# A change to a kernel

A Trainium2 kernel in raw Bass. Each change is traced through the code before it is run; then its result is given, and at the end why.

## The inputs

From the reference program:

~~~python
D_MODEL = 1024
BATCH = 1
SEQ = 1024
DEPTH = 1
A_GROUPS = 4
A_GROUP_CH = 128
A_CHUNK = 128
A_WIDTH = A_GROUPS * A_GROUP_CH
B_HEADS = 4
B_HEAD_DIM = 128
B_CONV = 4
B_CHUNK = 64
B_WIDTH = B_HEADS * B_HEAD_DIM
C_PATTERNS = ((128, 1), (512, 4), (2048, 16))
C_GROUPS = 3
C_HEADS = 4
C_HEAD_DIM = 128
C_BLOCK = 128
C_WIDTH = C_HEADS * C_HEAD_DIM
C_QK_W = C_GROUPS * C_WIDTH
REL_BUCKETS = 32
REL_MAX_DIST = 2048
N_BRANCH = 3
BRANCH_W = 512
N_IN = 2 * A_WIDTH + 4 * B_WIDTH + 2 * B_HEADS + 2 * C_QK_W + C_WIDTH + N_BRANCH * D_MODEL
MOE_GROUPS = 4
MOE_EXPERTS_PER_GROUP = 8
MOE_EXPERTS = MOE_GROUPS * MOE_EXPERTS_PER_GROUP
MOE_TOPK = 2
MOE_FF = 512
MOE_BLOCK = 128
EPS = 1e-6
kernel_name = 'hybrid_gated_parallel_mixers_hier_moe'
~~~

The reference program's inputs, by name, type and shape:

~~~text
x: float32 [1, 1024, 1024]
norm_mix_g: float32 [1, 1024]
w_in: float32 [1, 1024, 9736]
a_ln_g: float32 [1, 512]
a_ln_b: float32 [1, 512]
a_w_s: float32 [1, 4, 128, 128]
a_b_s: float32 [1, 4, 128]
b_conv_w: float32 [1, 4, 1536]
b_a_log: float32 [1, 4]
b_dt_bias: float32 [1, 4]
b_norm_g: float32 [1, 128]
rel_bias: float32 [32, 12]
w_branch: float32 [1, 3, 512, 1024]
w_out: float32 [1, 1024, 1024]
norm_ffn_g: float32 [1, 1024]
w_group: float32 [1, 1024, 4]
w_expert: float32 [1, 1024, 32]
w1: float32 [1, 32, 1024, 512]
w3: float32 [1, 32, 1024, 512]
w2: float32 [1, 32, 512, 1024]
final_norm_g: float32 [1024]
~~~

## The kernel

This version passes the check below. Parts that the changes do not touch are left out, as marked.

~~~python
import math
from contextlib import ExitStack
import numpy as np
import concourse.bass as bass
from concourse import mybir
F32 = mybir.dt.float32
F32R = mybir.dt.float32r
I32 = mybir.dt.int32
ALU = mybir.AluOpType
ACT = mybir.ActivationFunctionType
AX = mybir.AxisListType.X
P = 128
T = 1024
D = 1024
NT = T // P
KD = D // P
EPS = 1e-6
HALF = 512
# ... lines 19 to 22 left out
X_GROUPS = ((0, 1), (1, 2), (2, 4), (4, 8))
# ... lines 24 to 46 left out
HD = 128
# ... lines 48 to 59 left out
NX = 32
# ... lines 61 to 65 left out
class Region:
    def __init__(self, nc, base):
        self.nc, self.at = nc, base
    def __call__(self, name, shape, dt=F32):
        size = 4 * int(np.prod(shape[1:]))
        t = self.nc.alloc_sbuf_tensor_at(name, list(shape), dt, offset=self.at)
        self.at += (size + 31) // 32 * 32
        return t
# ... lines 74 to 80 left out
    at = 0
    for (window, dil), cols in zip(PATTERNS, BAND_COLS):
# ... lines 83 to 99 left out
    def link(self, ins):
        ins.then_inc(self.sem, 1)
        self.n += 1
        self.eng.wait_ge(self.sem, self.n if self.i is None else self.i * self.per + self.n)
def build(nc, x, w_in_t, w_first, g_mix, a_ws_t, a_bs, a_gb, sel, relb, conv_w, b_hv, b_ng, b_masks, w_br, w_o, g_ffn, w_r, iotas, tok_ids, w_e, g_fin, out):
    ctx = ExitStack()
    with ctx:
# ... lines 107 to 114 left out
        ss = const("ss", [P, NT])
        rs = const("rs", [P, NT])
        ba = const("ba", [P, NT, 8])
        rs_t = const("rs_t", [P, NT])
# ... lines 119 to 145 left out
        END_CONST = const.at
        low = Region(nc, END_CONST)
# ... lines 148 to 165 left out
        psum = ctx.enter_context(nc.psum_tensor("psum", [P, 8 * HALF], F32))
        ps = [psum[:, b * HALF:(b + 1) * HALF] for b in range(8)]
# ... lines 168 to 172 left out
        nd = nc.dram_tensor("attention_scratch", [NH, T, 3 * (HD + 2)], F32).ap()
# ... lines 174 to 237 left out
        s_ss = sem("sums_of_squares")
        s_ms = sem("mean_squares")
        s_rt = sem("roots")
# ... lines 241 to 285 left out
        S = rb("S", [P, NH, P])
# ... lines 287 to 344 left out
        def banks4(b):
            return ps[b].rearrange("p (h n) -> p h n", h=NH)
# ... lines 347 to 379 left out
        XB_AT = rx2.at
# ... lines 381 to 415 left out
        ohb_over = Region(nc, DTMP_AT)("r_ohb_over", [P, 2 * NT, N_OVER])
        goh = rr("r_goh", [P, NT, 4])
        cand = Region(nc, rr.at)("r_cand", [P, NT, 8])
        selt = rr("r_selt", [P, 3, 4, 8])
        oh = rr("r_oh", [P, 2, NT, 8])
        assert rr.at <= TEMP_AT + 4 * (6 * NH * P + 3 * T + 2 * HALF), rr.at
# ... lines 422 to 444 left out
        s_cnt = sem("expert_counts")
# ... lines 446 to 449 left out
        FF = HD * NH
        rm = Region(nc, LATE)
# ... lines 452 to 458 left out
        e_raw = rm("e_raw", [P, 6, 4 * FF])
        e_h = rm("e_h", [P, 6, 4 * FF], F32R)
        e_l = rm("e_l", [P, 6, 4 * FF], F32R)
        xT_h = rm("xT_h", [P, KD, P], F32R)
        xT_l = rm("xT_l", [P, KD, P], F32R)
        sg = rm("sg", [P, FF])
        assert rm.at <= XB_AT, (rm.at, XB_AT)
        rm2 = Region(nc, XB_AT)
        xb = rm2("xb", [P, D])
        hid = rm2("hid", [P, FF])
# ... lines 469 to 474 stand in the diff
        opad = rq2("r_opad", [P, NX], I32)
        opadf = rq2("r_opadf", [P, NX])
        opre = rq2("r_opre", [P, 2, NX // 2 + NX])
# ... lines 478 to 482 left out
        print("RM2", rm2.at, XB_AT, rm.at, X2_AT)
        assert rm2.at <= TEMP_AT + 4 * (6 * NH * P + 3 * T + 2 * HALF) + 4 * D and rq2.at <= E_AT + 4 * 2 * 6 * 4 * FF
        h2s = nc.dram_tensor("h2_scratch", [2 * T, D], F32).ap()
        ybs = nc.dram_tensor("expert_rows", [2 * T, D], F32).ap()
        s_er = [sem(f"expert_weights_loaded{c}") for c in range(6)]
        s_eh13, s_eh2 = sem("up_weights_high"), sem("down_weights_high")
        s_el13, s_el2 = sem("up_weights_low"), sem("down_weights_low")
        s_e13 = sem("up_chunks_used")
# ... lines 491 to 497 left out
        s_xl = sem("rows_low")
        s_si = sem("silu")
        s_hd = sem("hidden")
        s_th = sem("hidden_transposed")
        s_hh2 = sem("hidden_high")
        s_hl2 = sem("hidden_low")
        s_ye = sem("expert_rows_out")
        s_ys = sem("expert_rows_stored")
        rf = Region(nc, E_AT)
        yg = rf("yg", [P, NT, 2, D])
        diag = rf("diag", [P, NT, 2, P])
        fjunk = rf("fjunk", [P, D])
        assert rf.at <= E_AT + 4 * 10 * 4 * FF
# ... lines 511 to 517 stand in the diff
        s_fx = sem("final_gain_loaded")
        s_f3 = sem("x3_made")
        s_fo = sem("output_made")
        s_out = sem("output_stored")
        block = ctx.enter_context(nc.Block())
        def mm3(out_ap, lh, ll, rh, rl, first, last):
            nc.tensor.matmul(out_ap, ll, rh, start=first, stop=False)
            nc.tensor.matmul(out_ap, lh, rl, start=False, stop=False)
            return nc.tensor.matmul(out_ap, lh, rh, start=False, stop=last)
# ... lines 527 to 536 left out
        def _(sp):
# ... lines 538 to 636 left out
            def load_chunk(b, e, c):
                src = w_e[bass.ds(e, 1), c].rearrange("a s p f -> p (a s) f")
                sp.dma_start(e_raw[:, c].rearrange("p (s f) -> p s f", s=2), src).then_inc(s_er[c], 16)
            def load_expert(b, e, chunks):
                for c in chunks:
                    sp.wait_ge(*((s_el13, b * 4 + (c - 3)) if c < 4 else (s_el2, b * 2 + (c - 5))))
# ... lines 643 to 661 left out
            sp.dma_start(gfin[:], g_fin).then_inc(s_fx, 16)
# ... lines 663 to 666 left out
            for t in FINAL:
                sp.wait_ge(s_fo, FINAL.index(t) + 1)
                sp.dma_start(out[t * P:(t + 1) * P, :], x3[:, t]).then_inc(s_out, 16)
            sp.wait_ge(s_out, 16 * NT)
        @block.gpsimd
        def _(pool):
# ... lines 673 to 699 left out
            def table(h):
# ... lines 701 to 703 left out
                for g in range(3):
                    n, end = BAND_COLS[g], BAND_ALL - BAND_AT[g]
                    for first, cols, rows_ in ((0, slice(0, n), P),) if g < 2 else ((0, slice(HD // 2, HD), HD // 2), (HD // 2, slice(0, HD // 2), HD // 2)):
                        pool.dma_start(c_tab[first:first + rows_, end - n + cols.start:end - n + cols.stop],
                                       bass.AP(tensor=frs.tensor, offset=(4 * g + h) * BIAS_LEN + at + first + cols.start,
                                               ap=[[1, rows_], [1, cols.stop - cols.start]])).then_inc(s_ctab, 16)
# ... lines 710 to 720 left out
            def rows_stored(j):
# ... lines 722 to 724 left out
                one, four, sixteen = (nd[h, :, g * (HD + 2):(g + 1) * (HD + 2)] for g in range(3))
                pool.dma_start(one[t * P:(t + 1) * P], row[:, 0]).then_inc(done, 16)
# ... lines 727 to 800 left out
            def store(b, first=False):
# ... lines 802 to 805 left out
                pool.wait_ge(s_ye, b * 2 + 2)
# ... lines 807 to 824 left out
            with pool.Fori(NX, NX + N_OVER) as b:
                with pool.If(b < nb):
# ... lines 827 to 830 left out
                    pool.wait_ge(s_ye, b * 2 + 2)
# ... lines 832 to 838 left out
        def _(act):
            junk = psum[:, 6 * HALF:8 * HALF]
            def x_squares(t):
# ... lines 842 to 844 left out
                nc.scalar.activation(junk, xs[:, t], ACT.Square, accum_out=ss[:, t:t + 1]).then_inc(s_ss0, 1)
            def x_root(n):
                act.wait_ge(s_ms0, n + 1)
                tiles = slice(*X_GROUPS[n])
                nc.scalar.activation(rs[:, tiles], ss[:, tiles], ACT.Sqrt).then_inc(s_rt0, 1)
            def w_high(c):
# ... lines 851 to 853 left out
                nc.scalar.copy(chunk_cols(w_h[:, c % 2], c), chunk_cols(wraw, c)).then_inc(s_wh, 1)
            def h_high(t):
                for q in range(2):
                    n = 2 * t + q
                    act.wait_ge(s_xt, n + 1)
                    nc.scalar.copy(hT_h[:, 4 * q:4 * q + 4, t * P:(t + 1) * P], banks4(2 + n % 4)).then_inc(s_hh, 1)
            def evacuate(n):
# ... lines 861 to 864 left out
                if c == 0:
                    nc.scalar.copy(cv[:, g, CW:2 * CW], bank[:, 0:CW])
                    nc.scalar.copy(ba[:, g], bank[:, CW:CWX]).then_inc(s_ev, 1)
                elif c < CH_VA:
                    nc.scalar.copy(cv[:, 2 * g:2 * g + 2, 0:CW], two).then_inc(s_ev, 1)
                elif c < CH_U:
                    for a in range(2):
                        t = 2 * g + a
                        ins = nc.scalar.activation(av[:, t, (c - CH_VA) * CW:(c - CH_VA + 1) * CW], two[:, a], ACT.Gelu_apprx_tanh,
                                                   accum_out=a_sum2[:, c - CH_VA, t:t + 1])
# ... lines 875 to 878 left out
                else:
# ... lines 880 to 889 left out
                    elif CH_QK <= c < CH_Z and (c - CH_QK) % 3:
                        d = 4 ** ((c - CH_QK) % 3)
                        o = stage[:, r % RING].rearrange("p (r b q) -> p b r q", r=d, b=2)[:, g % 2]
                        nc.scalar.copy(o, bank.rearrange("p (q r) -> p r q", r=d)).then_inc(s_ev, 1)
                    else:
                        nc.scalar.copy(o, bank).then_inc(s_ev, 1)
            def v_squares(t):
# ... lines 897 to 899 left out
                nc.scalar.activation(ps[6], av[:, t], ACT.Square, bias=a_sum[:, t:t + 1], accum_out=a_sq[:, t:t + 1]).then_inc(s_asq, 1)
            def conv_silu(n):
                act.wait_ge(s_bconv, n + 1)
                nc.scalar.activation(co[:, n % 2], co[:, n % 2], ACT.Silu).then_inc(s_bsilu, 1)
                if n < NQ:
# ... lines 905 to 907 left out
                    nc.scalar.activation(b_sq[:, n % 2], co[:, n % 2], ACT.Square).then_inc(s_bsq, 1)
# ... lines 909 to 924 left out
            def probs_out(j):
# ... lines 926 to 929 left out
                nc.scalar.copy(c_pt[:, j % 2, 0:n], psum[:, 4 * HALF:4 * HALF + n]).then_inc(s_pt2, 1)
# ... lines 931 to 938 left out
            def rows_out(j):
                act.wait_ge(s_pv, j + 1)
                nc.scalar.copy(c_row[:, j % 3, :, 0:HD], ps[6][:, 0:3 * HD].rearrange("p (g n) -> p g n", g=3)).then_inc(s_yc, 1)
# ... lines 942 to 944 left out
            def rows_turned(h, r):
# ... lines 946 to 948 left out
                nc.scalar.copy(c_yt[:, r * HALF:(r + 1) * HALF], ps[7]).then_inc(s_yo, 1)
# ... lines 950 to 976 left out
            for n in range(FIRST_GROUPS, N_SLOT):
# ... lines 978 to 993 left out
                if n == A_SQ_SLOT + NT:
                    act.wait_ge(s_avs, 1)
                    nc.scalar.activation(a_sq[:], a_sq[:], ACT.Sqrt).then_inc(s_art, 1)
# ... lines 997 to 1019 left out
            def r_out(i, l, u):
                act.wait_ge(s_tr, 12 * i + 2 * (l - 1) + u + 1)
                nc.scalar.copy(Ri[:, (2 * i + u) % 4], banks4(2 + u)).then_inc(s_r, 1)
            def vn_out(t):
                act.wait_ge(s_v, t + 1)
                nc.scalar.copy(vn[:, t % 2], banks4(7)).then_inc(s_vn, 1)
            def o_out(t):
# ... lines 1027 to 1029 left out
                nc.scalar.copy(o_sb[:, t % 4], banks4(7)).then_inc(s_oe, 1)
# ... lines 1031 to 1033 left out
                nc.scalar.activation(o_sq[:, t % 2], o_sb[:, t % 4], ACT.Square, scale=float(HD) ** -0.5).then_inc(s_oq, 1)
# ... lines 1035 to 1045 left out
            def y_high(br, k):
                act.wait_ge(s_yl, 16 * (br + 1))
                nc.scalar.copy(y_h[br % 2][:, k], y_raw[br % 2][:, k]).then_inc(s_yh, 1)
            def branch_high(m):
                act.wait_ge(s_br[m % 3], 16 * (m // 3 + 1))
                nc.scalar.copy(br_h[:, m % 3], br_raw[:, m % 3]).then_inc(s_bh, 1)
# ... lines 1052 to 1054 left out
            def wo_high(k):
                act.wait_ge(s_wor, 16 * (k + 1))
                nc.scalar.copy(wo_h[:, k], wo_raw[:, k]).then_inc(s_woh, 1)
            def m_high(k):
                for h in range(2):
                    tok = slice(h * HALF, (h + 1) * HALF)
                    act.wait_ge(s_mg, 2 * (2 * NB + k) + h + 1)
                    nc.scalar.copy(m_h[:, k, tok], merged[:, k, tok]).then_inc(s_mh, 1)
            def h2_out(t):
                for q in range(2):
# ... lines 1065 to 1067 left out
                    nc.scalar.copy(h2T[:, t % 2, 4 * q:4 * q + 4], banks4(q)).then_inc(s_h2, 1)
# ... lines 1069 to 1105 left out
            for m in range(3 * NB):
# ... lines 1107 to 1113 left out
                if m in WO_AT:
                    wo_high(WO_AT.index(m))
                if br == 2:
                    m_high(k)
            for t in range(NT):
# ... lines 1119 to 1123 left out
                nc.scalar.activation(junk2[:], x2[:, t], ACT.Square, accum_out=ss[:, t:t + 1]).then_inc(s_q2, 1)
                act.wait_ge(s_m2, t + 1)
                nc.scalar.activation(rs[:, t:t + 1], ss[:, t:t + 1], ACT.Sqrt).then_inc(s_r2, 1)
            h2_out(NT - 1)
            def high(b, c, peeled):
                act.wait_ge(s_er[c], b * 16 + 16)
                if not peeled:
                    if c < 4:
                        act.wait_ge(s_e13, b * 4 + (c - 3))
                    else:
                        act.wait_ge(s_e2, b * 2 + (c - 5))
                nc.scalar.copy(e_h[:, c], e_raw[:, c]).then_inc(s_eh13 if c < 4 else s_eh2, 1)
            def rows_high(b):
                for r in range(2):
                    act.wait_ge(s_tx, b * 2 + (r + 1))
                    nc.scalar.copy(xT_h[:, 4 * r:4 * r + 4], banks4(r)).then_inc(s_xh, 1)
            def silu(b):
                act.wait_ge(s_e13, b * 4 + 2)
# ... lines 1142 to 1150 stand in the diff
                for r in range(2):
                    act.wait_ge(s_e2, b * 2 + 2)
                    nc.scalar.copy(yb[:, r * HALF:(r + 1) * HALF], ps[4 + r]).then_inc(s_ye, 1)
# ... lines 1154 to 1172 stand in the diff
                silu(b)
                rows_high(b + 1)
                high(b + 1, 3, False)
                rows_out(b - 1, first)
                hidden_high(b)
                for c in range(4, 6):
                    high(b, c, False)
# ... lines 1180 to 1189 stand in the diff
            act.wait_ge(s_rd1, OVER_READ)
            nb = act.value_load(bexp[0:1, N_OVER:N_OVER + 1], min_val=NX, max_val=NX + N_OVER)
            with act.Fori(NX, NX + N_OVER) as b:
                with act.If(b < nb):
                    act.wait_ge(s_e2, b * 2)
                    for c in range(4):
                        high(b, c, False)
                    rows_high(b)
                    silu(b)
                    hidden_high(b)
                    for c in range(4, 6):
# ... lines 1201 to 1221 stand in the diff
            cd = Chain(dve, s_cd)
            def x_mean(n):
                four = slice(*X_GROUPS[n])
                dve.wait_ge(s_ss0, X_GROUPS[n][1])
                nv.tensor_scalar(ss[:, four], ss[:, four], 1.0 / D, EPS, ALU.mult, ALU.add).then_inc(s_ms0, 1)
                dve.wait_ge(s_rt0, n + 1)
                cd.link(nv.reciprocal(rs[:, four], rs[:, four]))
                cd.link(nv.scalar_tensor_tensor(rs_t[:, four], ss[:, four], -0.5, rs[:, four], ALU.mult, ALU.mult))
                cd.link(nv.tensor_tensor(rs_t[:, four], rs_t[:, four], rs[:, four], ALU.mult))
                nv.scalar_tensor_tensor(rs[:, four], rs_t[:, four], 1.5, rs[:, four], ALU.add, ALU.mult).then_inc(s_rs0, 1)
                dve.wait_ge(s_rs0, n + 1)
            def x_normalized(t):
                dve.wait_ge(s_grow, 16)
                nv.scalar_tensor_tensor(xs[:, t], xs[:, t], rs[:, t:t + 1], grow[:], ALU.mult, ALU.mult).then_inc(s_xn, 1)
            def h_low(t):
                for q in range(2):
                    n = 2 * t + q
                    o = (slice(None), slice(4 * q, 4 * q + 4), slice(t * P, (t + 1) * P))
                    dve.wait_ge(s_hh, n + 1)
                    nv.tensor_tensor(hT_l[o], banks4(2 + n % 4), hT_h[o].bitcast(F32), ALU.subtract).then_inc(s_hl, 1)
            def w_low(c):
                dve.wait_ge(s_wh, c + 1)
                nv.tensor_tensor(chunk_cols(w_l[:, c % 2], c), chunk_cols(wraw, c), chunk_cols(w_h[:, c % 2], c).bitcast(F32), ALU.subtract).then_inc(s_wl, 1)
            def bias_out():
                for b in range(2):
                    w = min(HALF, BIAS_LEN - b * HALF)
                    dve.wait_ge(s_frmm, b + 1)
                    nv.tensor_copy(c_fr[:, b * HALF:b * HALF + w], ps[2 + b][0:12, 0:w]).then_inc(s_fr, 1)
# ... lines 1250 to 1254 left out
            def v_roots():
                dve.wait_ge(s_asq, NT)
                nv.tensor_scalar(a_sq[:], a_sq[:], 1.0 / NC, EPS, ALU.mult, ALU.add).then_inc(s_avs, 1)
                dve.wait_ge(s_art, 1)
                cd.link(nv.reciprocal(a_sq[:], a_sq[:]))
# ... lines 1260 to 1265 left out
            def y_gated(n):
                o = a_u[:, n % NH, (n // NH) * HALF:(n // NH + 1) * HALF]
                dve.wait_ge(s_asv, n + 1)
                dve.wait_ge(s_ev, groups_done(CH_B - 1))
                sv, g = banks4(2 + n % 4), n % NH
# ... lines 1271 to 1290 left out
            def small_math(part):
                if part == 0:
# ... lines 1293 to 1297 left out
                    nv.tensor_scalar(qs[:], ps[7][:, 0:NT * NQ].rearrange("p (t n) -> p t n", n=NQ), EPS, None, ALU.add).then_inc(s_bm, 1)
# ... lines 1299 to 1312 left out
                elif part == 3:
# ... lines 1314 to 1316 left out
                    nv.tensor_tensor(gall[:, 1], gall[:, 1], gall[:, 0], ALU.subtract).then_inc(s_bm, 1)
# ... lines 1318 to 1355 left out
            def group_maxima(h):
                dve.wait_ge(s_cr, 16 * (h + 1))
                cd.link(nv.reduce_max(c_mx[:], c_all[:, :, :, HD], AX))
                nv.tensor_tensor(c_w[:], c_all[:, :, :, HD], c_mx[:].to_broadcast([P, NT, 3]), ALU.subtract).then_inc(s_cm, 1)
# ... lines 1360 to 1440 left out
            def decayed(t, a):
                b = 6 if t == 1 else 4
                dve.wait_ge(s_kk, 2 * t + 1 + a)
                if a == 0:
                    dve.wait_ge(s_de, t + 1)
                    nv.tensor_tensor(AT[:, t % 6], decay[:, t % 2], banks4(b), ALU.mult).then_inc(s_al, 1)
                else:
                    nv.tensor_tensor(LT[:, t % 4], decay[:, t % 2], banks4(b + 1), ALU.mult).then_inc(s_al, 1)
# ... lines 1449 to 1453 left out
            def masked(i, l, u):
                dve.wait_ge(s_pp, 12 * i + 2 * (l - 1) + u + 1)
                nv.tensor_tensor(Pm[:, u], banks4(u), bheads(b_lev[:, 1 + l]), ALU.mult).then_inc(s_p, 1)
            def corrected(i, l, u):
                dve.wait_ge(s_x, 12 * i + 2 * (l - 1) + u + 1)
                o = Di[:, (2 * i + u) % 4] if l < LEVELS - 1 else Ri[:, (2 * i + u) % 4]
                nv.tensor_tensor(o, o, banks4(u), ALU.subtract).then_inc(s_d, 1)
# ... lines 1461 to 1471 left out
            def o_norm(t, part):
                y, o = o_y[:, t % 4], o_t[:, t % 2]
                if part == 1:
# ... lines 1475 to 1478 left out
                    nv.scalar_tensor_tensor(o, banks4(b), EPS, y, ALU.add, ALU.mult).then_inc(s_n1, 1)
# ... lines 1480 to 1491 left out
            def y_low(br, k):
                u = br % 2
                dve.wait_ge(s_yh, NH * br + k + 1)
                nv.tensor_tensor(y_l[u][:, k], y_raw[u][:, k], y_h[u][:, k].bitcast(F32), ALU.subtract).then_inc(s_yl2, 1)
            def branch_low(m):
                u = m % 3
                dve.wait_ge(s_bh, m + 1)
                nv.tensor_tensor(br_l[:, u], br_raw[:, u], br_h[:, u].bitcast(F32), ALU.subtract).then_inc(s_bl, 1)
# ... lines 1500 to 1510 left out
            def wo_low(k):
                dve.wait_ge(s_woh, k + 1)
                nv.tensor_tensor(wo_l[:, k], wo_raw[:, k], wo_h[:, k].bitcast(F32), ALU.subtract).then_inc(s_wol, 1)
            def m_low(k):
                for h in range(2):
                    tok = slice(h * HALF, (h + 1) * HALF)
                    dve.wait_ge(s_mh, 2 * k + h + 1)
                    nv.tensor_tensor(m_l[:, k, tok], merged[:, k, tok], m_h[:, k, tok].bitcast(F32), ALU.subtract).then_inc(s_ml, 1)
            nv.memset(S[:], 0.0).then_inc(s_su, 1)
            nv.memset(eps_col[:], EPS).then_inc(s_eps, 1)
# ... lines 1521 to 1630 left out
            def row_tile(t):
                one = slice(t, t + 1)
# ... lines 1633 to 1638 left out
                nv.tensor_scalar(ss[:, one], ss[:, one], 1.0 / D, EPS, ALU.mult, ALU.add).then_inc(s_m2, 1)
# ... lines 1640 to 1648 left out
                nv.scalar_tensor_tensor(xn2[:, t % 2], x2[:, t], rs[:, one], gffn[:], ALU.mult, ALU.mult).then_inc(s_xn2, 1)
# ... lines 1650 to 1662 left out
            def route(n):
                t0, t1 = ROUTE_GROUPS[n]
                S, g = slice(t0, t1), t1 - t0
# ... lines 1666 to 1690 left out
            def placed(n):
                t0, t1 = ROUTE_GROUPS[n]
                S, g = slice(t0, t1), t1 - t0
# ... lines 1694 to 1700 left out
                for_pairs = dsum[:, :, S].rearrange("p a (t n) -> p a t n", n=1).to_broadcast([P, 2, g, P])
                r.link(nv.tensor_tensor(o[:, 0:2 * g].rearrange("p (a t) n -> p a t n", a=2), for_pairs,
                                        iotp[:].rearrange("p (a t n) -> p a t n", a=1, t=1).to_broadcast([P, 2, g, P]), ALU.is_equal))
                assert r.n == PLACED[n], r.n
# ... lines 1705 to 1716 stand in the diff
                Z = NX // 2
                r.link(nv.tensor_copy(opre[:, 0, Z:], opadf[:]))
                for a in range(5):
                    src, dst, d = opre[:, a % 2], opre[:, 1 - a % 2], 1 << a
                    r.link(nv.tensor_tensor(dst[:, Z:], src[:, Z:], src[:, Z - d:Z + NX - d], ALU.add))
                ends = opre[:, 1, Z:]
                r.link(nv.tensor_tensor(opadf[:], ends, opadf[:], ALU.subtract))
                r.link(nv.tensor_tensor(otmp[:], O[:], opadf[:].rearrange("p (a t n) -> p a t n", a=1, t=1).to_broadcast([P, 2, NT, NX]), ALU.mult))
# ... lines 1725 to 1768 left out
            def low(b, c):
                dve.wait_ge(*((s_eh13, b * 4 + (c + 1)) if c < 4 else (s_eh2, b * 2 + (c - 3))))
                nv.tensor_tensor(e_l[:, c], e_raw[:, c], e_h[:, c].bitcast(F32),
                                 ALU.subtract).then_inc(s_el13 if c < 4 else s_el2, 1)
            def rows_low(b):
                for r_ in range(2):
                    dve.wait_ge(s_xh, b * 2 + (r_ + 1))
                    nv.tensor_tensor(xT_l[:, 4 * r_:4 * r_ + 4], banks4(r_), xT_h[:, 4 * r_:4 * r_ + 4].bitcast(F32),
                                     ALU.subtract).then_inc(s_xl, 1)
            def hidden(b):
                dve.wait_ge(s_si, b + 1)
                dve.wait_ge(s_e13, b * 4 + 4)
# ... lines 1781 to 1803 stand in the diff
            def down_low(b):
                for c in range(4, 6):
                    low(b, c)
            def dve_block(b):
                next_low(b)
                hidden(b)
# ... lines 1810 to 1818 stand in the diff
            assert r.n == OVER_READ, r.n
# ... lines 1820 to 1828 stand in the diff
            cd.link(nv.tensor_scalar(m1[:], md[:], 1.0, None, ALU.add))
            cd.link(nv.reciprocal(m1[:], m1[:]))
            cd.link(nv.tensor_tensor(gates2[:, :, 0:1], gp[:], m1[:], ALU.mult))
            cd.link(nv.tensor_tensor(gates2[:, :, 1:2], gates2[:, :, 0:1], md[:], ALU.mult))
            nb = dve.value_load(bexp[0:1, N_OVER:N_OVER + 1], min_val=NX, max_val=NX + N_OVER)
            with dve.Fori(NX, NX + N_OVER) as b:
                with dve.If(b < nb):
                    for c in range(4):
                        low(b, c)
                    rows_low(b)
                    hidden(b)
                    hidden_low(b)
                    down_low(b)
            for t in SUMMED:
                for a in range(2):
                    ins = nv.tensor_scalar(diag[:, t, a], ident[:], gates2[:, t, a:a + 1], None, ALU.mult)
                ins.then_inc(s_dg, 1)
# ... lines 1846 to 1877 stand in the diff
            pe.wait_ge(s_cst, 3)
            def x_transposed(t):
                pe.wait_ge(s_xn, t + 1)
# ... lines 1881 to 1888 left out
            def first_chunk(t):
# ... lines 1890 to 1894 left out
                wh, wl, tile = chunk_cols(w_h[:, 0], 0), chunk_cols(w_l[:, 0], 0), slice(t * P, (t + 1) * P)
                for k in range(KD):
                    ins = mm3(ps[t % 2][:, 0:CWX], hT_h[:, k, tile], hT_l[:, k, tile], wh[:, k], wl[:, k], k == 0, k == KD - 1)
                ins.then_inc(s_grp, 1)
            def half_group(n, half):
# ... lines 1900 to 1905 left out
                if c < CH_U:
                    t = 2 * g + half
                    tile = slice(t * P, (t + 1) * P)
                    for k in range(KD):
                        ins = mm3(ps[n % 2][:, half * CW:(half + 1) * CW], hT_h[:, k, tile], hT_l[:, k, tile], wh[:, k], wl[:, k],
                                  k == 0, k == KD - 1)
                else:
                    a, tok = slice((g // 2) * P, (g // 2 + 1) * P), slice((g % 2) * HALF, (g % 2 + 1) * HALF)
                    for k in range(4 * half, 4 * half + 4):
                        ins = mm3(ps[n % 2], wh[:, k, a], wl[:, k, a], hT_h[:, k, tok], hT_l[:, k, tok], k == 0, k == KD - 1)
                if half == 1:
                    ins.then_inc(s_grp, 1)
            def bias_products():
# ... lines 1919 to 1921 left out
                for b in range(2):
                    w = min(HALF, BIAS_LEN - b * HALF)
                    mm(ps[2 + b][0:12, 0:w], c_relb[:], c_sel[:, b * HALF:b * HALF + w], start=True, stop=True).then_inc(s_frmm, 1)
# ... lines 1925 to 2185 left out
            def out_half(t, r):
                tile, cols = slice(t * P, (t + 1) * P), slice(r * HALF, (r + 1) * HALF)
# ... lines 2188 to 2238 left out
            def counts():
# ... lines 2240 to 2242 left out
                mm(o, ones[:], Osum[:, NT - 1], start=False, stop=True).then_inc(s_cnt, 1)
            def overflow_table():
                pe.wait_ge(s_rd1, OVER_PLACED)
                for n in range(2 * NT):
                    ins = mm(ps[7][:, 0:N_OVER], ohp_over[:, n], ohb_over[:, n], start=n == 0, stop=n == 2 * NT - 1)
                ins.then_inc(s_ovt, 1)
# ... lines 2249 to 2268 left out
            def up(b):
                pe.wait_ge(s_xl, b * 2 + 2)
                for c in range(4):
                    pe.wait_ge(s_el13, b * 4 + (c + 1))
                    if c % 2 == 0 and not (isinstance(b, int) and b == 0):
                        pe.wait_ge((s_si, s_hd)[c // 2], b)
                    for kk in range(4):
                        k, cols = 4 * (c % 2) + kk, slice(kk * FF, (kk + 1) * FF)
                        ins = mm3(ps[2 + c // 2], xT_h[:, k], xT_l[:, k], e_h[:, c, cols], e_l[:, c, cols], k == 0, k == KD - 1)
                    ins.then_inc(s_e13, 1)
            def rows_transposed(b, peeled):
                pe.wait_ge(s_xb, b * 16 + 16)
                for r in range(2):
                    if not peeled:
                        pe.wait_ge(s_xl, b * 2 + (r - 1))
                    for j in range(4):
# ... lines 2285 to 2301 stand in the diff
                if not (isinstance(b, int) and b == 0):
                    pe.wait_ge(s_hl2, b)
                for k in range(4):
                    ins = nc.tensor.transpose(banks4(6)[:, k], hid[:, k * P:(k + 1) * P], ident[:])
                ins.then_inc(s_th, 1)
# ... lines 2307 to 2315 stand in the diff
            hidden_transposed(1)
            with pe.Fori(2, NX - 1) as b:
                up(b)
                rows_transposed(b + 1, False)
# ... lines 2320 to 2328 stand in the diff
                with pe.If(b < nb):
                    rows_transposed(b, False)
                    up(b)
                    hidden_transposed(b)
                    down(b)
# ... lines 2334 to 2341 stand in the diff
def delta_masks():
    a, b = np.arange(P)[:, None], np.arange(P)[None, :]
    masks = [1.0 * (a <= b), np.where(a <= b, 0.0, NEG)]
    for l in range(LEVELS):
# ... lines 2346 to 2350 left out
    at = [6152, 512, 768, 0, 256] + list(range(1024, 2560, CW))
# ... lines 2352 to 2359 left out
def layout_experts(w1, w3, w2):
    out = np.empty((w1.shape[0], 6, 2, P, D), np.float32)
    for at, w in ((0, w1), (2, w3)):
        out[:, at:at + 2] = w.reshape(-1, 2, 2, 2, P, NC).transpose(0, 1, 2, 4, 3, 5).reshape(-1, 2, 2, P, D)
    out[:, 4:6] = w2.reshape(-1, 2, 2, P, D)
# ... lines 2365 to 2372 left out
def kernel(**inputs):
# ... lines 2374 to 2379 left out
    rows = dict(
# ... lines 2381 to 2383 left out
        g_mix=lay(np.broadcast_to(a["norm_mix_g"][0], (P, D))),
# ... lines 2385 to 2393 left out
        w_br=lay(a["w_branch"][0].reshape(3, NH, P, D // P, P).transpose(0, 3, 2, 1, 4)),
        w_o=lay(a["w_out"][0].reshape(KD, P, D)),
        g_ffn=lay(np.broadcast_to(a["norm_ffn_g"][0], (P, D))),
# ... lines 2397 to 2408 left out
~~~

## The check

Each version is built for the chip and then run in the instruction-level simulator with its race detector on. The run must end, and the outputs must be finite and agree with the reference within bounds. A version can fail by a data race, a semaphore race, a deadlock, NaN or inf, wrong values, a read of memory that it has not written, or a refusal by the build. The simulator fills memory that was never written with NaN and refuses most reads of bytes that still belong to an earlier tile.

## Change 1, to the kernel above

~~~diff
--- before.py
+++ after.py
@@ -469,6 +469,8 @@
         hT2_h = rm2("hT2_h", [P, 4, P], F32R)
         hT2_l = rm2("hT2_l", [P, 4, P], F32R)
         yb = rm2("yb", [P, D])
+        hT3_h = Region(nc, XB_AT)("hT3_h", [P, 4, P], F32R)
+        hT3_l = Region(nc, XB_AT + 4 * FF)("hT3_l", [P, 4, P], F32R)
         rq = Region(nc, E_AT + 4 * (2 * 6 + 4) * 4 * FF)
         ohp_over = rq("r_ohp_over", [P, 2 * NT, P])
         rq2 = Region(nc, E_AT + 4 * (6 + 4) * 4 * FF)
@@ -511,7 +513,8 @@
         x3 = x2
         gfin = Region(nc, X2_AT - 4 * D)("gfin", [P, D])
         assert rm2.at <= X2_AT - 4 * D
-        FINAL, SUMMED = (1, 0, 3, 2, 5, 4, 6, 7), (0, 2, 4)
+        FINAL, SUMMED = (1, 0, 2, 3, 4, 5, 6, 7), (0, 2, 3, 4, 5, 6)
+        FINAL_GROUPS = ((0, 1), (1, 3), (3, 5), (5, 7), (7, 8))
         s_fg = [sem(f"rows_returned{t}") for t in range(NT)]
         s_dg = sem("gate_diagonals_made")
         s_fp = sem("rows_summed")
@@ -1142,9 +1145,9 @@
                 if not (isinstance(b, int) and b == 0):
                     act.wait_ge(s_hd, b)
                 nc.scalar.activation(sg[:], ps[2], ACT.Silu).then_inc(s_si, 1)
-            def hidden_high(b):
+            def hidden_high(b, to=hT2_h):
                 act.wait_ge(s_th, b + 1)
-                nc.scalar.copy(hT2_h[:], banks4(6)).then_inc(s_hh2, 1)
+                nc.scalar.copy(to[:], banks4(6)).then_inc(s_hh2, 1)
             def rows_out(b, first):
                 if not first:
                     act.wait_ge(s_ys, b * 16)
@@ -1154,19 +1157,19 @@
             for c in range(4):
                 high(0, c, True)
             rows_high(0)
-            for c in range(3):
+            high(1, 0, False)
+            silu(0)
+            for c in range(1, 3):
                 high(1, c, False)
-            silu(0)
             rows_high(1)
             high(1, 3, False)
             hidden_high(0)
             for c in range(4, 6):
                 high(0, c, True)
-            def last_high(b):
-                for c in range(4, 6):
-                    act.wait_ge(s_er[c], b * 16 + 16)
-                    act.wait_ge(s_e13, b * 4 + (c - 3))
-                    nc.scalar.copy(e_h[:, c - 4], e_raw[:, c]).then_inc(s_eh2, 1)
+            def last_high(b, c):
+                act.wait_ge(s_er[c], b * 16 + 16)
+                act.wait_ge(s_e13, b * 4 + (c - 3))
+                nc.scalar.copy(e_h[:, c - 4], e_raw[:, c]).then_inc(s_eh2, 1)
             def act_block(b, first):
                 for c in range(3):
                     high(b + 1, c, False)
@@ -1180,10 +1183,11 @@
             act_block(1, True)
             with act.Fori(2, NX - 1) as b:
                 act_block(b, False)
-            last_high(NX - 1)
             silu(NX - 1)
+            last_high(NX - 1, 4)
+            hidden_high(NX - 1, hT3_h)
+            last_high(NX - 1, 5)
             rows_out(NX - 2, False)
-            hidden_high(NX - 1)
             nc.scalar.activation(gd[:], gd[:], ACT.Exp).then_inc(s_gx, 1)
             nc.scalar.activation(md[:], md[:], ACT.Exp).then_inc(s_gx, 1)
             rows_out(NX - 1, False)
@@ -1201,21 +1205,22 @@
                         high(b, c, False)
                     rows_out(b, False)
             def x3_squares(n):
-                t = FINAL[n]
                 act.wait_ge(s_f3, n + 1)
                 if n:
                     act.wait_ge(s_ss, n)
-                nc.scalar.activation(fjunk[:], x3[:, t], ACT.Square, accum_out=ss[:, t:t + 1]).then_inc(s_ss, 1)
-            def x3_root(n):
-                t = FINAL[n]
-                act.wait_ge(s_ms, n + 1)
-                nc.scalar.activation(rs[:, t:t + 1], ss[:, t:t + 1], ACT.Sqrt).then_inc(s_rt, 1)
+                nc.scalar.activation(fjunk[:], x3[:, FINAL[n]], ACT.Square, accum_out=ss[:, n:n + 1]).then_inc(s_ss, 1)
+            def x3_root(i):
+                tiles = slice(*FINAL_GROUPS[i])
+                act.wait_ge(s_ms, i + 1)
+                nc.scalar.activation(rs[:, tiles], ss[:, tiles], ACT.Sqrt).then_inc(s_rt, 1)
             nc.scalar.activation(rs_t[:, 0:1], ones[:, 0:1], ACT.Sqrt).then_inc(s_rt, 1)
-            for n in range(NT):
-                x3_squares(n)
-                if n:
-                    x3_root(n - 1)
-            x3_root(NT - 1)
+            for i, (n0, n1) in enumerate(FINAL_GROUPS):
+                x3_squares(n0)
+                if i:
+                    x3_root(i - 1)
+                for n in range(n0 + 1, n1):
+                    x3_squares(n)
+            x3_root(len(FINAL_GROUPS) - 1)
         @block.vector
         def _(dve):
             nv = nc.vector
@@ -1705,12 +1710,13 @@
             def rows_of(at, n, table, z):
                 r.link(nv.tensor_scalar(z, table, 0.0, float(NO_ROW), ALU.is_equal, ALU.mult))
                 r.link(nv.scalar_tensor_tensor(ridx[:, at:at + n], z, -1.0, table, ALU.add, ALU.add))
+            def counts_read():
+                dve.wait_ge(s_cnt, 1)
+                r.link(nv.tensor_scalar(opadf[:], ps[3][:, NT * NX:(NT + 1) * NX], 1.0, -1.0, ALU.max, ALU.add))
             def overflow_places():
                 r.link(nv.memset(opre[:], 0.0))
                 r.link(nv.tensor_tensor(gd[:], lg[:, :, 0:4], gm[:].to_broadcast([P, NT, 4]), ALU.subtract))
                 r.link(nv.tensor_tensor(md[:], m2[:], m1[:], ALU.subtract))
-                dve.wait_ge(s_cnt, 1)
-                r.link(nv.tensor_scalar(opadf[:], ps[3][:, NT * NX:(NT + 1) * NX], 1.0, -1.0, ALU.max, ALU.add))
                 r.link(nv.tensor_copy(opad[:], opadf[:]))
                 r.link(nv.tensor_scalar(opad[:], opad[:], -P, None, ALU.bitwise_and))
                 r.link(nv.tensor_copy(opadf[:], opad[:]))
@@ -1781,23 +1787,22 @@
                 if not (isinstance(b, int) and b == 0):
                     dve.wait_ge(s_th, b)
                 nv.tensor_tensor(hid[:], sg[:], ps[3], ALU.mult).then_inc(s_hd, 1)
-            def hidden_low(b):
+            def hidden_low(b, high=hT2_h, to=hT2_l):
                 dve.wait_ge(s_hh2, b + 1)
-                nv.tensor_tensor(hT2_l[:], banks4(6), hT2_h[:].bitcast(F32), ALU.subtract).then_inc(s_hl2, 1)
+                nv.tensor_tensor(to[:], banks4(6), high[:].bitcast(F32), ALU.subtract).then_inc(s_hl2, 1)
             low(0, 0)
+            counts_read()
+            for c in range(1, 4):
+                low(0, c)
             rows_low(0)
-            low(0, 1)
             overflow_places()
-            low(0, 2)
-            low(0, 3)
             overflow()
             def next_low(b):
                 for c in range(3):
                     low(b + 1, c)
-            def last_low(b):
-                for c in range(4, 6):
-                    dve.wait_ge(s_eh2, b * 2 + (c - 3))
-                    nv.tensor_tensor(e_l[:, c - 4], e_raw[:, c], e_h[:, c - 4].bitcast(F32), ALU.subtract).then_inc(s_el2, 1)
+            def last_low(b, c):
+                dve.wait_ge(s_eh2, b * 2 + (c - 3))
+                nv.tensor_tensor(e_l[:, c - 4], e_raw[:, c], e_h[:, c - 4].bitcast(F32), ALU.subtract).then_inc(s_el2, 1)
             def next_rows_low(b):
                 rows_low(b + 1)
                 low(b + 1, 3)
@@ -1810,9 +1815,10 @@
                 next_rows_low(b)
                 hidden_low(b)
                 down_low(b)
+            hidden(0)
+            rows_low(1)
             next_low(0)
-            hidden(0)
-            next_rows_low(0)
+            low(1, 3)
             hidden_low(0)
             dve.wait_ge(s_ovt, 1)
             rows_of(NX, N_OVER, ps[7][:, 0:N_OVER], otab[:])
@@ -1820,9 +1826,10 @@
             down_low(0)
             with dve.Fori(1, NX - 1) as b:
                 dve_block(b)
-            last_low(NX - 1)
             hidden(NX - 1)
-            hidden_low(NX - 1)
+            last_low(NX - 1, 4)
+            hidden_low(NX - 1, hT3_h, hT3_l)
+            last_low(NX - 1, 5)
             dve.wait_ge(s_gx, 2)
             cd.link(nv.reduce_sum(gp[:], gd[:], AX))
             cd.link(nv.reciprocal(gp[:], gp[:]))
@@ -1846,32 +1853,38 @@
             def x3_made(n):
                 t = FINAL[n]
                 if t in SUMMED:
-                    dve.wait_ge(s_fp, SUMMED.index(t) + 1)
-                    nv.tensor_tensor(x3[:, t], x3[:, t], psum[:, SUMMED.index(t) * D:(SUMMED.index(t) + 1) * D], ALU.add).then_inc(s_f3, 1)
+                    k = SUMMED.index(t)
+                    dve.wait_ge(s_fp, k + 1)
+                    nv.tensor_tensor(x3[:, t], x3[:, t], psum[:, k % 4 * D:(k % 4 + 1) * D], ALU.add).then_inc(s_f3, 1)
                 else:
                     dve.wait_ge(s_fg[t], 32)
                     cd.link(nv.scalar_tensor_tensor(x3[:, t], yg[:, t, 0], gates2[:, t, 0:1], x3[:, t], ALU.mult, ALU.add))
                     nv.scalar_tensor_tensor(x3[:, t], yg[:, t, 1], gates2[:, t, 1:2], x3[:, t], ALU.mult, ALU.add).then_inc(s_f3, 1)
-            def x3_mean(n):
-                one = slice(FINAL[n], FINAL[n] + 1)
-                dve.wait_ge(s_ss, n + 1)
-                nv.tensor_scalar(ss[:, one], ss[:, one], 1.0 / D, EPS, ALU.mult, ALU.add).then_inc(s_ms, 1)
-            def x3_scaled(n):
-                t, one = FINAL[n], slice(FINAL[n], FINAL[n] + 1)
-                dve.wait_ge(s_rt, n + 2)
-                cd.link(nv.reciprocal(rs[:, one], rs[:, one]))
-                cd.link(nv.scalar_tensor_tensor(rs_t[:, one], ss[:, one], -0.5, rs[:, one], ALU.mult, ALU.mult))
-                cd.link(nv.tensor_tensor(rs_t[:, one], rs_t[:, one], rs[:, one], ALU.mult))
-                cd.link(nv.scalar_tensor_tensor(rs[:, one], rs_t[:, one], 1.5, rs[:, one], ALU.add, ALU.mult))
-                nv.scalar_tensor_tensor(x3[:, t], x3[:, t], rs[:, one], gfin[:], ALU.mult, ALU.mult).then_inc(s_fo, 1)
+            def x3_mean(i):
+                tiles = slice(*FINAL_GROUPS[i])
+                dve.wait_ge(s_ss, FINAL_GROUPS[i][1])
+                nv.tensor_scalar(ss[:, tiles], ss[:, tiles], 1.0 / D, EPS, ALU.mult, ALU.add).then_inc(s_ms, 1)
+            def x3_scaled(i):
+                tiles = slice(*FINAL_GROUPS[i])
+                dve.wait_ge(s_rt, i + 2)
+                cd.link(nv.reciprocal(rs[:, tiles], rs[:, tiles]))
+                cd.link(nv.scalar_tensor_tensor(rs_t[:, tiles], ss[:, tiles], -0.5, rs[:, tiles], ALU.mult, ALU.mult))
+                cd.link(nv.tensor_tensor(rs_t[:, tiles], rs_t[:, tiles], rs[:, tiles], ALU.mult))
+                cd.link(nv.scalar_tensor_tensor(rs[:, tiles], rs_t[:, tiles], 1.5, rs[:, tiles], ALU.add, ALU.mult))
+                for n in range(*FINAL_GROUPS[i]):
+                    t = FINAL[n]
+                    nv.scalar_tensor_tensor(x3[:, t], x3[:, t], rs[:, n:n + 1], gfin[:], ALU.mult, ALU.mult).then_inc(s_fo, 1)
             dve.wait_ge(s_fx, 16)
-            for n in range(NT + 2):
-                if n < NT:
+            for i, (n0, n1) in enumerate(FINAL_GROUPS):
+                x3_made(n0)
+                if i:
+                    x3_mean(i - 1)
+                for n in range(n0 + 1, n1):
                     x3_made(n)
-                if 1 <= n <= NT:
-                    x3_mean(n - 1)
-                if 2 <= n:
-                    x3_scaled(n - 2)
+                if i:
+                    x3_scaled(i - 1)
+            x3_mean(len(FINAL_GROUPS) - 1)
+            x3_scaled(len(FINAL_GROUPS) - 1)
         @block.tensor
         def _(pe):
             mm = nc.tensor.matmul
@@ -2285,17 +2298,18 @@
                         k = 4 * r + j
                         ins = nc.tensor.transpose(ps[r][:, j * P:(j + 1) * P], xb[:, k * P:(k + 1) * P], ident[:])
                     ins.then_inc(s_tx, 1)
-            def down(b, at=4):
-                pe.wait_ge(s_hl2, b + 1)
-                if not (isinstance(b, int) and b == 0):
-                    pe.wait_ge(s_ye, b * 2)
-                for c in range(4, 6):
+            def down(b, at=4, parts=(4, 5), hid_h=hT2_h, hid_l=hT2_l):
+                if parts[0] == 4:
+                    pe.wait_ge(s_hl2, b + 1)
+                    if not (isinstance(b, int) and b == 0):
+                        pe.wait_ge(s_ye, b * 2)
+                for c in parts:
                     pe.wait_ge(s_el2, b * 2 + (c - 3))
                     for kk in range(2):
                         k = 2 * (c - 4) + kk
                         for r in range(2):
                             cols = slice(kk * D + r * HALF, kk * D + (r + 1) * HALF)
-                            ins = mm3(ps[4 + r], hT2_h[:, k], hT2_l[:, k], e_h[:, at + c - 4, cols], e_l[:, at + c - 4, cols], k == 0, k == 3)
+                            ins = mm3(ps[4 + r], hid_h[:, k], hid_l[:, k], e_h[:, at + c - 4, cols], e_l[:, at + c - 4, cols], k == 0, k == 3)
                     ins.then_inc(s_e2, 1)
             def hidden_transposed(b):
                 pe.wait_ge(s_hd, b + 1)
@@ -2307,9 +2321,9 @@
             rows_transposed(0, True)
             unused_products(1, 4)
             up(0)
-            overflow_table()
             rows_transposed(1, False)
             hidden_transposed(0)
+            overflow_table()
             up(1)
             rows_transposed(2, False)
             down(0)
@@ -2320,9 +2334,10 @@
                 down(b - 1)
                 hidden_transposed(b)
             up(NX - 1)
-            down(NX - 2)
+            down(NX - 2, parts=(4,))
             hidden_transposed(NX - 1)
-            down(NX - 1, at=0)
+            down(NX - 2, parts=(5,))
+            down(NX - 1, at=0, hid_h=hT3_h, hid_l=hT3_l)
             pe.wait_ge(s_rd1, OVER_READ)
             nb = pe.value_load(bexp[0:1, N_OVER:N_OVER + 1], min_val=NX, max_val=NX + N_OVER)
             with pe.Fori(NX, NX + N_OVER) as b:
@@ -2334,8 +2349,10 @@
             for n, t in enumerate(SUMMED):
                 pe.wait_ge(s_dg, n + 1)
                 pe.wait_ge(s_fg[t], 32)
+                if n >= 4:
+                    pe.wait_ge(s_f3, FINAL.index(SUMMED[n - 4]) + 1)
                 for r in range(2):
-                    b, cols = 2 * n + r, slice(r * HALF, (r + 1) * HALF)
+                    b, cols = 2 * (n % 4) + r, slice(r * HALF, (r + 1) * HALF)
                     mm(ps[b], diag[:, t, 0], yg[:, t, 0, cols], start=True, stop=False)
                     ins = mm(ps[b], diag[:, t, 1], yg[:, t, 1, cols], start=False, stop=True)
                 ins.then_inc(s_fp, 1)
~~~

### Trace

1. Hunks in order.
- Aliases `hT3_h` at `XB_AT` and `hT3_l` at `XB_AT + 4 * FF`.
- `FINAL`, `SUMMED` and new `FINAL_GROUPS`.
- ACT: `hidden_high` takes a target. In the prologue `silu(0)` follows `high(1, 0)`. `last_high` is split by chunk and the tail reordered.
- ACT final: squares go to `ss[:, n]`, roots per group.
- DVE: `counts_read` is split out, so all four `low(0, c)` precede `overflow_places`. `hidden(0)` and `rows_low(1)` come earlier; `last_low` is split; final means and scales are grouped, with sums from PSUM pair `k % 4`.
- PE: `down` gets `parts`; `overflow_table` moves behind `hidden_transposed(0)`; the last `down(30)` is split around `hidden_transposed(31)`; the final sums reuse banks behind `s_f3`.

2. Bytes of the alias. FF = 512, so `4 * FF` = 2048. `hT3_h` is 4*128*4 = 2048 bytes and `hT3_l` the same; together they are exactly `xb` (4096 bytes), and `hid` starts after it. Last main reader of `xb`: `rows_transposed(31)`, in the trip b = 30 of `pe.Fori(2, NX - 1)`. ACT writes `hT3_h` after `act.wait_ge(s_th, 32)`, raised by a PE transpose issued later. The Trainium skill states that matmuls complete in program order, so `xb` has been read. DVE writes `hT3_l` after `s_hh2` reaches 32.

3. Can the gather of overflow block 32 overwrite hT3 while `down(31)` reads it? `store` contains `pool.wait_ge(s_ye, b * 2 + 2)`. For b = 31 that is 64, raised by `rows_out(31)`, which waits `s_e2` ≥ 64, the end of `down(31)`. The call of `store(31)` and the overflow gather are in left-out lines. The printed lines show the protection in `store` and give no path around it. In the overflow blocks hT2 is used again, and ACT first waits `s_e2` ≥ 64.

4. Tail of PE, NX = 32. `up(31)`. Then `down(30, parts=(4,))` waits `s_hl2` 31, `s_ye` 60 (`rows_out(29)` in the last ACT trip), and `s_el2` 61. `hidden_transposed(31)` waits `s_hd` 32 and `s_hl2` 31, writing ps[6]. `down(30, parts=(5,))` waits `s_el2` 62 and reads hT2, which nobody overwrites now. ps[4] and ps[5] hold open groups, but the transpose goes to bank 6, so its clearing of bits stays there. `down(31)` defaults to parts (4, 5), waits `s_hl2` 32, `s_ye` 62, `s_el2` 63 and 64.

5. Tail cycle? ACT: `silu(31)` waits `s_e13` 126 and `s_hd` 31; `last_high(31, 4)` waits `s_e13` 125; `hidden_high` waits `s_th` 32; `last_high(31, 5)` 126; `rows_out(30)` waits `s_e2` 62. DVE: `hidden(31)` waits `s_si` 32, `s_e13` 128 and `s_th` 31; `last_low` 4 waits `s_eh2` 63; `hidden_low` waits `s_hh2` 32; `last_low` 5 waits 64. PE needs `s_hd` 32 for the transpose, which depends only on `silu(31)` and `up(31)`; its second part needs `s_el2` 62 from the DVE loop. No cycle. `e_h[:, 0]` is overwritten only after chunk 0 of `up(31)`, and `e_h[:, 1]` after chunk 1.

6. Prologue, counts in PSUM. `counts_read` reads ps[3] columns 256 to 287. `up(0)` writes ps[3] from c = 2, after `pe.wait_ge(s_el13, 3)`. That is `low(0, 2)`, issued behind the link of `counts_read`, which waits for its own completion. Closed for this read. Whether the left-out tail of `overflow_places` still reads ps[3] is not visible. The chain still has the same total, since one link moved within it; `OVER_READ` is asserted. `low(0, 2)` and `low(0, 3)` now precede `overflow_places`; the printed scratch there (`opre`, `opadf`) lies in chunk 4 or 5 of `e_h`, not in `e_l[:, 2]` or `[:, 3]`.

7. Prologue progress. PE `up(0)` waits `s_xl` 2, which DVE gives after its four lows. ACT has done four highs and `rows_high(0)`. ACT `high(1, 0)` waits `s_e13` 1 and the load; `silu(0)` waits 2; `high(1, 2)` waits 3. `rows_high(1)` waits `s_tx` 4, from `rows_transposed(1)`, behind all of `up(0)`, so `xT_h` is free. DVE `hidden(0)` waits `s_si` 1 and `s_e13` 4; `rows_low(1)` waits `s_xh` 4; then lows 1 wait `s_eh13` 5 to 8. `hidden_low(0)` waits `s_hh2` 1. PE reaches `hidden_transposed(0)` without needing more than `s_hd` 1. No cycle in printed waits.

8. Does the later `overflow_table` lose its operands? It reads `ohp_over` at chunk 16 from E_AT: exactly `e_l[:, 4]` (16*128 floats = 2048). DVE writes that in `down_low(0)`, after `dve.wait_ge(s_ovt, 1)`. `high(0, 4)` and `high(0, 5)` on ACT can now run before the table, but they write `e_h` chunks 10 and 11. Scratch there (`opadf`, `opre`) is last used by DVE before `hidden(0)`, which precedes `s_th` 1 and so `high(0, 4)`. The other operand `ohb_over` sits at `DTMP_AT`, whose value is left out. `rows_high(1)`, `hidden_high(0)`, `high(0, 4)` and the gather of rows 2 are no longer behind the table, so an overlap there would be a race. No printed line shows one. The result goes to ps[7], which no prologue reader touches except `rows_of` after `s_ovt`.

9. Final groups. Trip i = 0: made(0), no mean. i = 1, (1, 3): made(1), mean(0) waits `s_ss` 1, made(2), scaled(0) waits `s_rt` 2. ACT: squares(0); squares(1), root(0) on `s_ms` 1, squares(2). Middle i = 3, (5, 7): mean(2) waits `s_ss` 5 over columns 3:5; squares(5) writes column 5, disjoint. Last: made(7), mean(3) waits 7, scaled(3) waits `s_rt` 5, mean(4) waits 8, scaled(4) waits 6. ACT raises `s_rt` 1 + 5 times. `ss`, `rs` and `rs_t` are all indexed by n, while x3 uses `FINAL[n]`; `rs[:, n:n + 1]` matches. The warm-up write of `rs_t[:, 0:1]` precedes `s_rt` 2 on ACT. The stores wait `s_fo` by `FINAL.index(t) + 1`, the order of the scales.

10. Reused banks. SUMMED has six entries. n = 0..3 fill bank pairs 0-1, 2-3, 4-5, 6-7. n = 4 (t = 5) waits `s_f3` ≥ FINAL.index(0)+1 = 2, after DVE read pair 0. n = 5 (t = 6) waits 3, after t = 2 read pair 1. DVE reads `k % 4`, waiting `s_fp` k+1. Does the wait cycle? made(2) needs only `s_fp` 2. Banks 6 and 7, newly used, had DVE readers `hidden_low` and `rows_of`, both before `s_dg`; ACT's bank 6 copy precedes `hidden_low`. `diag` is made for all six through `for t in SUMMED`, and `yg` is behind `s_fg[t]`. Operands are fp32 in SBUF with PSUM output, legal for PE; the DVE sum has one PSUM input.

11. Weighing. No printed line gives a fault. The riskiest new access is hT3 over `xb`, closed by `s_th` 32 on entry and `s_ye` 64 in `store` on exit. Remaining doubt lies in `DTMP_AT` and in the left-out tail of `overflow_places`; if either fails, a race would appear first. The forecast is that the version passes.

Verdict before the run: it passes the check (chance of passing: 76 in 100).

### Result

The version passed the check. It also gave the right result on a Trainium2 chip.

## Why change 1 passed

A near version failed with a data race:

~~~text
RaceCondition: Single-core race (core 0)
WRITE(hT2_h_209) without proper synchronization with prior op READ(hT2_h_209) which is PE instruction #9308, but this WRITE is only synchronized with PE instructions through #9302.
Prior Instruction I-13489 :  PE Matmult out=[dt.float32@psum_set+2560:[[4096, 128], [1, 512]]] in=[dt.float32r@e_h_202_set+10752:[[12288, 128], [1, 512]], dt.float32r@hT2_h_209_set+256:[[512, 128], [1, 128]]] start_tensor_calc=False stop_tensor_calc=False tile_size=(128, 128) tile_position=(0, 0) 
[cut]
~~~

From that version to this one:

~~~diff
--- before.py
+++ after.py
@@ -470,4 +470,6 @@
         hT2_l = rm2("hT2_l", [P, 4, P], F32R)
         yb = rm2("yb", [P, D])
+        hT3_h = Region(nc, XB_AT)("hT3_h", [P, 4, P], F32R)
+        hT3_l = Region(nc, XB_AT + 4 * FF)("hT3_l", [P, 4, P], F32R)
         rq = Region(nc, E_AT + 4 * (2 * 6 + 4) * 4 * FF)
         ohp_over = rq("r_ohp_over", [P, 2 * NT, P])
@@ -1144,7 +1146,7 @@
                     act.wait_ge(s_hd, b)
                 nc.scalar.activation(sg[:], ps[2], ACT.Silu).then_inc(s_si, 1)
-            def hidden_high(b):
+            def hidden_high(b, to=hT2_h):
                 act.wait_ge(s_th, b + 1)
-                nc.scalar.copy(hT2_h[:], banks4(6)).then_inc(s_hh2, 1)
+                nc.scalar.copy(to[:], banks4(6)).then_inc(s_hh2, 1)
             def rows_out(b, first):
                 if not first:
@@ -1184,5 +1186,5 @@
             silu(NX - 1)
             last_high(NX - 1, 4)
-            hidden_high(NX - 1)
+            hidden_high(NX - 1, hT3_h)
             last_high(NX - 1, 5)
             rows_out(NX - 2, False)
@@ -1786,7 +1788,7 @@
                     dve.wait_ge(s_th, b)
                 nv.tensor_tensor(hid[:], sg[:], ps[3], ALU.mult).then_inc(s_hd, 1)
-            def hidden_low(b):
+            def hidden_low(b, high=hT2_h, to=hT2_l):
                 dve.wait_ge(s_hh2, b + 1)
-                nv.tensor_tensor(hT2_l[:], banks4(6), hT2_h[:].bitcast(F32), ALU.subtract).then_inc(s_hl2, 1)
+                nv.tensor_tensor(to[:], banks4(6), high[:].bitcast(F32), ALU.subtract).then_inc(s_hl2, 1)
             low(0, 0)
             counts_read()
@@ -1827,5 +1829,5 @@
             hidden(NX - 1)
             last_low(NX - 1, 4)
-            hidden_low(NX - 1)
+            hidden_low(NX - 1, hT3_h, hT3_l)
             last_low(NX - 1, 5)
             dve.wait_ge(s_gx, 2)
@@ -2297,5 +2299,5 @@
                         ins = nc.tensor.transpose(ps[r][:, j * P:(j + 1) * P], xb[:, k * P:(k + 1) * P], ident[:])
                     ins.then_inc(s_tx, 1)
-            def down(b, at=4, parts=(4, 5)):
+            def down(b, at=4, parts=(4, 5), hid_h=hT2_h, hid_l=hT2_l):
                 if parts[0] == 4:
                     pe.wait_ge(s_hl2, b + 1)
@@ -2308,5 +2310,5 @@
                         for r in range(2):
                             cols = slice(kk * D + r * HALF, kk * D + (r + 1) * HALF)
-                            ins = mm3(ps[4 + r], hT2_h[:, k], hT2_l[:, k], e_h[:, at + c - 4, cols], e_l[:, at + c - 4, cols], k == 0, k == 3)
+                            ins = mm3(ps[4 + r], hid_h[:, k], hid_l[:, k], e_h[:, at + c - 4, cols], e_l[:, at + c - 4, cols], k == 0, k == 3)
                     ins.then_inc(s_e2, 1)
             def hidden_transposed(b):
@@ -2336,5 +2338,5 @@
             hidden_transposed(NX - 1)
             down(NX - 2, parts=(5,))
-            down(NX - 1, at=0)
+            down(NX - 1, at=0, hid_h=hT3_h, hid_l=hT3_l)
             pe.wait_ge(s_rd1, OVER_READ)
             nb = pe.value_load(bexp[0:1, N_OVER:N_OVER + 1], min_val=NX, max_val=NX + N_OVER)
~~~

The easiest place to break is the tail. PE now issues `hidden_transposed(NX - 1)` before `down(NX - 2, parts=(5,))`. ACT's `hidden_high(NX - 1)` waits only for `s_th` 32, raised by that transpose, so the wait does not cover the part of `down` issued after it. That part still reads block 30's hidden rows.

In the near version `hidden_high` wrote `hT2_h` there. The message says the write is synchronized with PE only through #9302, while the reader is #9308. That reader uses `hT2_h` at +256 (k = 2) and `e_h` at +10752 = 5 * 2048 + 512 (chunk 5, kk = 0, r = 1) and writes PSUM at +2560 (bank 5). This is a product of `down` part 5. The message does not name the trip, but #9308 is the sixth PE instruction after #9302, which fits the last of the six products for kk = 0 in the part issued behind the transpose, and the repair moves only block 31's hidden rows. So the reader is the split-off part of block 30.

The passing version sends block 31 to `hidden_high(NX - 1, hT3_h)` and `hidden_low(NX - 1, hT3_h, hT3_l)`, and `down` reads them through `hid_h` and `hid_l`. The new buffers fill the 4096 bytes of `xb`, whose last transposes in the main blocks precede the one that raises `s_th` 32. The deciding rule comes from code and message: a semaphore wait covers only PE work up to the instruction that raised it.

The trace in hindsight. The forecast was right. Steps 2 and 4 decided it: `s_th` 32 follows the main block reads of `xb`, and the late part 5 "reads hT2, which nobody overwrites now", which is the conflict the near version hit. Step 5 recounts correctly, with `s_e13` 125 and 126 and `s_el2` 62. Steps 3, 6 and 8 rested partly on left-out lines: the call of `store(31)` and the overflow gather, the tail of `overflow_places`, and `DTMP_AT`. The pass settles these for the simulator's race detector, on the paths that this run executed.

To carry over. When one stage's consumer is split around the instruction that signals the next stage's producer, check that the signal still covers every read of the shared buffer. If it does not, the next stage needs its own buffer, whose old readers lie before the signal, or its producer must wait for a later signal that covers those reads.
